# A change to a kernel

A Trainium2 kernel in Tile. Each change is traced through the code before it is run; then its result is given, and at the end why.

## The inputs

From the reference program:

~~~python
D_MODEL = 1024
BATCH = 1
SEQ = 2048
DEPTH = 1
DEC_BATCH = 8
DEC_SEQ = 16
PAST_LEN = 2048
CHUNK = 64
D_A = 1024
D_B = 1024
GMLP_CHUNK = 128
A_GROUPS = 8
A_GROUP_DIM = D_A // A_GROUPS
CONV_WIDTH = 31
CONV_HIST = CONV_WIDTH - 1
EPS = 1e-6
SPLITS = (D_A, 2 * D_A, 3 * D_A, 3 * D_A + D_B, 3 * D_A + 2 * D_B, 3 * D_A + 3 * D_B, 3 * D_A + 3 * D_B + D_MODEL)
IN_COLS = 3 * D_A + 3 * D_B + 2 * D_MODEL
kernel_name = 'streaming_gmlp_conformer_hybrid'
_first_inputs = setup_inputs
_narrow_inputs = setup_inputs
~~~

The reference program's inputs, by name, type and shape:

~~~text
x_prompt: float32 [1, 2048, 1024]
x_sample: float32 [8, 16, 1024]
state_conv: float32 [1, 8, 30, 1024]
c_prompt: float32 [1, 1024]
c_sample: float32 [8, 1024]
w_ada: float32 [1, 1024, 3072]
b_ada: float32 [1, 3072]
norm_g: float32 [1, 1024]
w_in: float32 [1, 1024, 8192]
b_in: float32 [1, 8192]
ln_v_g: float32 [1, 1024]
ln_v_b: float32 [1, 1024]
w_spatial: float32 [1, 8, 128, 128]
b_spatial: float32 [1, 8, 128]
conv_w: float32 [1, 31, 1024]
conv_b: float32 [1, 1024]
ln_c_g: float32 [1, 1024]
ln_c_b: float32 [1, 1024]
w_o_a: float32 [1, 1024, 1024]
w_o_b: float32 [1, 1024, 1024]
w_out: float32 [1, 1024, 1024]
final_g: float32 [1024]
~~~

## The kernel

This version passes the check below. Parts that the changes do not touch are left out, as marked.

~~~python
import heapq
from contextlib import ExitStack
import concourse.bass as bass
import concourse.tile as tile
from concourse import mybir
from concourse._compat import with_exitstack
from concourse.masks import make_identity
F32 = mybir.dt.float32
F32R = mybir.dt.float32r
AF = mybir.ActivationFunctionType
ALU = mybir.AluOpType
PSUM = bass.MemoryType.PSUM
P = 128
D = 1024
KC = D // P
NS = 8
LS = 16
SAMPLE = NS * LS
SEQ = 2048
TAPS = 31
HIST = TAPS - 1
# ... lines 22 to 27 stand in the diff
ADA = [(-3, False, False), (-0.5, True, True), (0.5, False, True), (1.5, False, False)]
XD = -6
DR = -2.8
CONV_RATE = 0.08
CONV_LATE = 4
CONV_FROM = (2, 12, 30)
CONV_STEP = (7, 6.3, 4.2)
GATE_AT = 5
LN_DUE = 0
PREP_DUE = 14
PREP_NB = 1
GROUPS = [(0, 768, 0), (0, 768, 768), (SAMPLE, 512, 1536)]
VC = 256
class Val:
    def __init__(self, plan, tag, shape, dt, name):
        self.plan, self.tag, self.shape, self.dt, self.name = plan, tag, shape, dt, name
        self.t = None
        self.uses = 0
        self.free_at = 0.0
        self.parts = {}
    def __getitem__(self, key):
        return self.t[key]
    def part(self, key):
        if key not in self.parts:
            self.parts[key] = Part(self)
        return self.parts[key]
# ... lines 54 to 58 left out
class Op:
    __slots__ = ("eng", "cost", "fn", "vals", "due", "nb", "step", "func", "n_deps", "users",
                 "ready", "seq", "lat")
class Plan:
# ... lines 63 to 77 left out
    def op(self, eng, cost, fn, reads=(), writes=(), due=0.0, nb=-1, step=None, func=None,
           commute=False, lat=0.0):
        o = Op()
        o.eng, o.cost, o.fn, o.due, o.nb, o.step, o.func = eng, cost, fn, due, nb, step, func
        o.lat = lat
        o.users, o.ready, o.seq = [], 0.0, len(self.ops)
        deps = set()
        vals = set()
        for x in reads:
            p = x if isinstance(x, Part) else x.part(None)
            vals.add(p.val)
            deps.update(p.writers)
            p.readers.append(o)
        for x in writes:
            p = x if isinstance(x, Part) else x.part(None)
            vals.add(p.val)
            if commute and p.commuting and not p.readers:
                p.writers.append(o)
                continue
            deps.update(p.readers)
            deps.update(p.writers)
            p.writers, p.readers, p.commuting = [o], [], commute
        deps.discard(o)
        for d in deps:
            d.users.append(o)
        o.n_deps = len(deps)
        o.vals = list(vals)
        for v in vals:
            v.uses += 1
        self.ops.append(o)
        return o
    def run(self):
# ... lines 110 to 122 left out
        at = 0
# ... lines 124 to 207 left out
def c_dve(n):
    return n / 960.0 + 0.13
def c_dve2(n):
    return n / 1920.0 + 0.13
def c_act(n, fixed=0.15):
    return n / 1200.0 + fixed
# ... lines 214 to 216 left out
def encoder_kernel(ctx: ExitStack, tc: tile.TileContext, xT, hist0, cT, w_ada, w_cols, w_v,
# ... lines 218 to 228 left out
    stp = ctx.enter_context(tc.tile_pool(name="st", bufs=2, space=PSUM))
# ... lines 230 to 242 left out
    def kd(shape, name):
        v = plan.val(None, shape, F32, name)
        v.t = drp.tile(shape, F32, name=name)
        v.uses = 1 << 30
        return v
    uid = [0]
    def slot(name, dt=F32):
        uid[0] += 1
        return plan.val("u", [P, UW], dt, f"{name}_{uid[0]}")
# ... lines 252 to 268 left out
    vec = kv([P, 15 * 8 + 24], "vec")
# ... lines 270 to 276 left out
    V_NORM, V_BIN, V_LVG, V_LVB, V_CB, V_LCG, V_LCB, V_FG, V_ADA = 0, 8, 72, 80, 88, 96, 104, 112, 120
    def col(base, j):
        return vec.t[:, base + j:base + j + 1]
    def dma(out_fn, in_ap, writes, nbytes, due=0.0, nb=-1, reads=(), extra=0.0):
        return op("sp", nbytes / 340e3 + extra, lambda: nc.sync.dma_start(out=out_fn(), in_=in_ap),
                  writes=writes, reads=reads, due=due, nb=nb, lat=2.0)
# ... lines 283 to 285 left out
    step_no = [0]
    def new_step():
        step_no[0] += 1
        return step_no[0]
    dma(lambda: cin.t, cT, [cin], 36 * 1024, due=-9)
    dma(lambda: vec.t, vecs, [vec], 64 * 1024, due=-9)
    op("dve", 0.15, lambda: nc.vector.tensor_scalar(
        vec.t[:, V_ADA + 8:V_ADA + 16], vec.t[:, V_ADA + 8:V_ADA + 16], 1.0, None, op0=ALU.add),
       reads=[vec], writes=[vec], due=-9)
    op("pool", 0.5, lambda: make_identity(nc, ident.t), writes=[ident])
    op("dve", 0.1, lambda: nc.vector.tensor_tensor(fold.t, ident.t[:, :9], ident.t[:, 9:18], op=ALU.add),
       reads=[ident], writes=[fold], due=-9)
    op("pool", 0.3, lambda: nc.gpsimd.memset(ones.t, 1.0), writes=[ones])
    op("act", 0.3, lambda: nc.scalar.activation(ones_r.t, ones.t, AF.Copy), reads=[ones], writes=[ones_r],
       due=-6)
    op("pool", 0.2, lambda: nc.gpsimd.memset(half.t, -0.5), writes=[half])
    op("act", 0.3, lambda: nc.scalar.activation(cin.t, cin.t, AF.Silu), reads=[cin], writes=[cin],
       due=-9, func="silu")
    op("dve", 0.2, lambda: nc.vector.tensor_copy(cr.t[:, :, :9], cin.t), reads=[cin], writes=[cr], due=-9)
    op("dve", 0.2, lambda: nc.vector.tensor_tensor(
        cr.t[:, :, 9:], cin.t, cr.t[:, :, :9].bitcast(F32), op=ALU.subtract), reads=[cin, cr], writes=[cr], due=-9)
    def unit(name):
        uid[0] += 1
        return plan.val("ws", [P, D], F32R, f"{name}{uid[0]}")
    def raw(name):
        uid[0] += 1
        return plan.val("wr", [P, D], F32, f"{name}{uid[0]}")
# ... lines 313 to 321 stand in the diff
        def view(v):
            return v.t[:, :n].rearrange("p (a b) -> p a b", a=shape[0])
        dma(lambda: view(wr), src, [wr], n * P * 4, due=due - 2)
        halved(wr, lambda: wr.t[:, :n], wh, lambda: wh.t[:, :n], wl, lambda: wl.t[:, :n], n, due - 0.8)
        return wh, wl, view
    HB = D // 2
    kept = {}
    def weight_pair(wi, gi, due):
        us = [unit(f"w{i}") for i in range(7)]
        if wi in kept:
            store_ = kept[wi]
            for i, u in enumerate(us):
                op("sp", D * 512 / 340e3, lambda i=i, u=u: nc.sync.dma_start(
                    out=u.t.bitcast(F32), in_=store_.t[:, i, :]), reads=[store_.part(i)], writes=[u],
                   due=due - 2.5 + 0.25 * i, lat=2.0)
            return us
        r1, r2, ss = raw("ra"), raw("rb"), raw("rs")
        for r, i in ((r1, wi), (r2, wi + 1)):
            dma(lambda r=r: r.t, w_cols[i], [r], D * 512, due=due - 3)
        def tt(o, oh, a, ah, b, bh, sign, d):
            op("dve", c_dve(HB), lambda: nc.vector.tensor_tensor(
                o.t[:, oh * HB:oh * HB + HB], a.t[:, ah * HB:ah * HB + HB], b.t[:, bh * HB:bh * HB + HB],
                op=ALU.add if sign > 0 else ALU.subtract), reads=[a, b], writes=[o], due=d)
        d = due - 1.3
        halved(r1, lambda: r1.t, us[0], lambda: us[0].t, us[1], lambda: us[1].t, D, d)
        tt(ss, 1, r2, 0, r2, 1, 1, d)
        tt(ss, 0, ss, 1, r1, 0, -1, d + 0.1)
        halved(ss, lambda: ss.t, us[2], lambda: us[2].t, us[3], lambda: us[3].t, D, d + 0.3)
        tt(r2, 0, r1, 0, r2, 0, -1, d + 0.4)
# ... lines 351 to 361 stand in the diff
        for i, u in enumerate(us):
            op("sp", D * 512 / 340e3, lambda i=i, u=u: nc.sync.dma_start(
                out=store_.t[:, i, :], in_=u.t.bitcast(F32)), reads=[u], writes=[store_.part(i)],
               due=due + 0.25 * i, lat=2.0)
        return us
    AW = 256
    def ada(name, q, at, due, whole):
        ps = bank(f"ada{name}{q}")
        for ks in (range(0, 3), range(3, 6), range(6, 8)):
            m = len(ks) * AW
            w = slot("wa")
            dma(lambda w=w, m=m: w.t[:, :m], w_ada[:, at + ks[0] * AW:at + ks[0] * AW + m], [w], m * P * 4, due=due)
            if whole:
                def mm4(w=w, ks=ks):
                    for z, k in enumerate(ks):
                        nc.tensor.matmul(ps.t[:9, :AW], cin.t[:, k, :], w.t[:, z * AW:(z + 1) * AW],
                                         start=(k == 0), stop=(k == KC - 1))
                op("pe", len(ks) * 0.43, mm4, reads=[w, cin], writes=[ps], due=due)
                continue
            wh, wl = slot("wah", F32R), slot("wal", F32R)
            op("act", c_act(m, 0.1), lambda w=w, wh=wh, m=m: nc.scalar.activation(
                wh.t[:, :m], w.t[:, :m], AF.Copy), reads=[w], writes=[wh], due=due)
            op("dve", c_dve(m), lambda w=w, wh=wh, wl=wl, m=m: nc.vector.tensor_tensor(
                wl.t[:, :m], w.t[:, :m], wh.t[:, :m].bitcast(F32), op=ALU.subtract),
               reads=[w, wh], writes=[wl], due=due)
            def mm(wh=wh, wl=wl, ks=ks):
                for z, k in enumerate(ks):
                    for i, x in enumerate((wh, wl)):
                        nc.tensor.matmul(ps.t[:18, :AW], cr.t[:, k, :], x.t[:, z * AW:(z + 1) * AW],
                                         start=(k == 0 and i == 0), stop=(k == KC - 1 and i == 1))
            op("pe", len(ks) * 0.22, mm, reads=[wh, wl, cr], writes=[ps], due=due)
        a = slot("ada")
        rows = 9 if whole else 18
        op("act", 0.35, lambda: nc.scalar.activation(a.t[:rows, :AW], ps.t[:rows, :AW], AF.Copy),
           reads=[ps], writes=[a], due=due)
        def tr():
            for i in range(2):
                nc.tensor.matmul(ps.t[:, AW + 9 * i:AW + 9 * i + 9], a.t[:rows, i * P:(i + 1) * P], fold.t[:rows, :],
# ... lines 400 to 421 left out
    def rstd(ps, nt, due, name, scale=1.0 / D):
# ... lines 423 to 430 left out
    def over_partitions(hi, lo, cuts, due, name, scale=1.0):
# ... lines 432 to 442 left out
    def spread(r, nt, cuts, due, name, direct=False):
# ... lines 444 to 468 left out
    def both(v):
        return [v.part(0), v.part(1)]
    def split(src, n, due, name):
        hi, lo = slot(f"{name}h", F32R), slot(f"{name}l", F32R)
# ... lines 473 to 478 left out
    def product(wi, acts, cuts, name):
        st = new_step()
        wh, wl, _ = weight(w_cols[wi].rearrange("p (k c) -> p k c", k=KC), (KC, P), st, name)
        ps = pair(name)
        state = {"n": 0}
        for k in range(KC):
            hi, lo = acts[k][:2]
            reads = acts[k][2] if len(acts[k]) > 2 else [hi, lo]
            def mm(k=k, hi=hi, lo=lo):
                first, last = state["n"] == 0, state["n"] == KC - 1
                state["n"] += 1
                ks = slice(k * P, (k + 1) * P)
                for i, (a, b) in enumerate(((wh, hi), (wh, lo), (wl, hi))):
                    for z, (c0, cw_) in enumerate(cuts):
                        nc.tensor.matmul(ps.t[:, z, :cw_], a.t[:, ks], b.t[:, c0:c0 + cw_],
                                         start=first and i == 0, stop=last and i == 2)
            op("pe", 3 * len(cuts) * c_mm(cuts[0][1]), mm, reads=[wh, wl, *reads], writes=[ps], due=st + k * 0.1,
               step=st, commute=True)
        return ps, st
    def p2(v, nh):
        return v.t[:, :2 * nh].rearrange("p (a b) -> p a b", a=2)
    def halves(n):
        return [(0, n // 2), (n // 2, n // 2)]
    def strassen(wi, bias, gi, hx, n, name, func=None, table=None, off=0):
        nh = n // 2
        st = new_step()
        st2 = new_step()
        x1h, x1l, x2h, x2l, x3h, x3l, x4 = weight_pair(wi, gi, st)
# ... lines 507 to 511 left out
        def prod(wn, xn, acc, part, first, step, due):
            wh, wl, ho, lo_ = W[wn]
            xs = [hx[xn, k] for k in range(4)]
            def mm():
                for k in range(4):
                    hi, lo, xo, _ = xs[k]
# ... lines 518 to 526 left out
        def snap(i, z, due, f=AF.Identity, t=None):
            op("act", c_act(nh, 0.28), lambda: nc.scalar.activation(half(i, z), B(), f, bias=col(bias, i)),
               reads=[bk, vec], writes=[out[i].part(z)], due=due, func=t)
# ... lines 530 to 537 left out
        op("dve", c_dve(nh), lambda: nc.vector.tensor_tensor(half(1, 1), C(), half(1, 1), op=ALU.add),
# ... lines 539 to 541 left out
        op("dve", c_dve(n), lambda: nc.vector.tensor_tensor(
            out[0].t[:, off:off + n].rearrange("p (a b) -> p a b", a=2), ac.t[:, :, :nh],
            out[0].t[:, off:off + n].rearrange("p (a b) -> p a b", a=2), op=ALU.add),
           reads=[pa, pc, *both(out[0])], writes=both(out[0]), due=st2 + 1)
        snap(1, 0, st2 + 1, func or AF.Identity, table)
        if func:
            op("act", c_act(nh), lambda: nc.scalar.activation(half(1, 1), half(1, 1), func),
               reads=[out[1].part(1)], writes=[out[1].part(1)], due=st2 + 1, func=table)
            op("act", c_act(n), lambda: nc.scalar.activation(
                out[0].t[:, off:off + n], out[0].t[:, off:off + n], func),
               reads=both(out[0]), writes=both(out[0]), due=st2 + 1.1, func=table)
        return out, st2
    away = {(x, j): kd([P, UW], f"away_{x}{j}") for x in ("ya", "ma", "gb", "mb", "dw", "g", "gs") for j in range(KC)}
    def put(x, j, v, n, due, parts_=None, off=0):
        a = away[x, j]
        op("sp", n * 512 / 340e3, lambda: nc.sync.dma_start(out=a.t[:, :n], in_=v.t[:, off:off + n]),
           reads=parts_ or [v], writes=[a], due=due, lat=2.0)
    def get(x, j, n, due, nb):
        a, v = away[x, j], slot(f"{x}b")
        op("sp", n * 512 / 340e3, lambda: nc.sync.dma_start(out=v.t[:, :n], in_=a.t[:, :n]),
           reads=[a], writes=[v], due=due, nb=nb, lat=2.0)
        return v
    def segments(gi, b0, bn):
        ns, npr, p0 = GROUPS[gi]
        out = []
        if b0 < ns:
            out.append((0, b0, min(bn, ns - b0)))
        if b0 + bn > ns:
            a = max(b0, ns)
            out.append((a - b0, SAMPLE + p0 + a - ns, b0 + bn - a))
        return out
    def load_x(k, gi, b0, bn, due, nb):
        x = slot(f"x{k}")
        def go():
            for o, c, m in segments(gi, b0, bn):
                nc.sync.dma_start(out=x.t[:, o:o + m], in_=xT[k * P:(k + 1) * P, c:c + m])
        op("sp", bn * 512 / 340e3, go, writes=[x], due=due, nb=nb, lat=2.0)
        return x
    class H:
# ... lines 581 to 585 left out
        def parts(self, k, halves_=(0, 1)):
            keys = (self.first if 0 in halves_ else []) + (["pb"] if 1 in halves_ else [])
            return [v.part(x) for v in (self.hi[k], self.lo[k]) for x in keys]
    def prepare(gi, due, nb, dr=None):
        ns, npr, _ = GROUPS[gi]
# ... lines 591 to 606 left out
        for k in range(KC):
            x = xs[k]
            dk = due + k * 0.1 if nb >= 0 else ADA[k // 2][0] + 0.05
            hi, lo = h.hi[k], h.lo[k]
# ... lines 611 to 638 left out
    def combined(h, due):
        n, nh = h.n, h.nh
# ... lines 641 to 676 left out
        def place(d):
# ... lines 678 to 680 left out
    W_U, W_GA, W_GLA, W_GLB, W_GB, W_MA, W_MB, W_OA, W_OB, W_OUT = (8 * i for i in range(10))
    B_U, B_GA, B_GLA, B_GLB, B_GB, B_MA, B_MB = (V_BIN + 8 * i for i in (0, 2, 3, 4, 5, 6, 7))
# ... lines 683 to 685 left out
    def mixing_setup():
# ... lines 687 to 692 left out
        for h in range(2):
# ... lines 694 to 697 left out
            for i in range(4):
                j = 4 * h + i
                op("dve", 0.27, lambda i=i, j=j, ps=ps: nc.vector.scalar_tensor_tensor(
                    mix.t[:, j, :], ps.t[:, i * P:(i + 1) * P], col(V_LVB, j), mix.t[:, j, :],
                    op0=ALU.mult, op1=ALU.add), reads=[ps, mix, vec], writes=[mix.part(j)], due=7)
    def sample_blocks(due):
        blocks = [slot("wmsA"), slot("wmsB")]
        for b, (j0, nj) in zip(blocks, ((0, 6), (6, 2))):
            op("pool", 1.0, lambda b=b, nj=nj: nc.gpsimd.memset(b.t[:, :nj * P], 0.0), writes=[b], due=due)
            for s in range(NS):
                op("sp", 0.2, lambda b=b, s=s, j0=j0, nj=nj: nc.sync.dma_start(
                    out=b.t[s * LS:(s + 1) * LS, :nj * P].rearrange("p (j q) -> p j q", q=P)[
                        :, :, s * LS:(s + 1) * LS],
                    in_=wsT[:LS, j0:j0 + nj, :LS]), reads=[b], writes=[b.part(s)], due=due, lat=2.0)
# ... lines 712 to 715 left out
    def group(gi, h, prep_next):
        ns, npr, p0 = GROUPS[gi]
        n = ns + npr
        nt, nh = n // P, n // 2
        last = gi == len(GROUPS) - 1
        cuts = halves(n)
        s0 = step_no[0]
        ssum = slot("dsum")
        goff = ns - HIST if ns else 0
        def conv_rows(j, g, gs, sta):
            gb2 = both(g)
            if gi == 0:
                op("pool", 0.2, lambda: nc.gpsimd.memset(g.t[:, :HIST], 0.0), writes=[g.part("h")], due=sta + 2)
            else:
                op("act", 0.2, lambda: nc.scalar.activation(
                    g.t[:, goff:goff + HIST], hist[gi - 1].t[:, j, :], AF.Copy),
                   reads=[hist[gi - 1].part(j)] + ([gs.part("b")] if ns else []), writes=[g.part("h")],
                   due=sta + 2)
            op("act", 0.2, lambda: nc.scalar.activation(
                hist[gi].t[:, j, :], g.t[:, goff + npr:goff + npr + HIST], AF.Copy), reads=gb2,
               writes=[hist[gi].part(j)], due=sta + 3)
            put("g", j, g, npr + HIST, sta + 3, [g.part("h"), *gb2], goff)
            if ns:
                put("gs", j, gs, NS * SW, sta + 3, [gs.part("h"), gs.part("b")])
        def conv(j, at):
            g = get("g", j, npr + HIST, at - 0.5, int(at) - 3)
            if ns:
                gs = get("gs", j, NS * SW, at - 0.5, int(at) - 3)
                g3 = lambda: gs.t[:, :NS * SW].rearrange("p (s l) -> p s l", l=SW)
            dw = slot(f"dw{j}")
            op("act", c_act(npr, 0.28), lambda: nc.scalar.activation(
                dw.t[:, ns:n], g.t[:, :npr], AF.Identity, bias=col(V_CB, j), scale=cw.t[:, j, 0:1]),
               reads=[g, cw, vec], writes=[dw.part("p")], due=at)
            if ns:
                op("act", c_act(ns, 0.28), lambda: nc.scalar.activation(
                    dw.t[:, :ns].rearrange("p (s l) -> p s l", l=LS), g3()[:, :, :LS], AF.Identity,
                    bias=col(V_CB, j), scale=cw.t[:, j, 0:1]), reads=[gs, cw, vec],
                   writes=[dw.part("s")], due=at)
            for q in range(1, TAPS):
                d = at + CONV_LATE + q * CONV_RATE
                if ns:
                    op("dve", c_dve(ns), lambda q=q: nc.vector.scalar_tensor_tensor(
                        dw.t[:, :ns].rearrange("p (s l) -> p s l", l=LS), g3()[:, :, q:q + LS],
                        cw.t[:, j, q:q + 1], dw.t[:, :ns].rearrange("p (s l) -> p s l", l=LS),
                        op0=ALU.mult, op1=ALU.add), reads=[gs, cw], writes=[dw.part("s")], due=d)
                op("dve", c_dve(npr), lambda q=q: nc.vector.scalar_tensor_tensor(
                    dw.t[:, ns:n], g.t[:, q:q + npr], cw.t[:, j, q:q + 1], dw.t[:, ns:n],
                    op0=ALU.mult, op1=ALU.add), reads=[g, cw], writes=[dw.part("p")], due=d)
            dp = [dw.part("p"), dw.part("s")] if ns else [dw.part("p")]
            d = at + CONV_LATE + TAPS * CONV_RATE
            if j == 0:
                op("act", c_act(n), lambda: nc.scalar.activation(ssum.t[:, :n], dw.t[:, :n], AF.Copy),
                   reads=dp, writes=[ssum], due=at)
            else:
                op("dve", c_dve(n), lambda: nc.vector.tensor_tensor(
                    ssum.t[:, :n], ssum.t[:, :n], dw.t[:, :n], op=ALU.add),
                   reads=[ssum, *dp], writes=[ssum], due=d)
            put("dw", j, dw, n, d, dp)
        def glu_plain(j):
            psb, stb = product(W_GLB + j, hall, cuts, f"glb{gi}_{j}")
            sig = slot(f"sg{j}")
            op("act", c_act(n), lambda: nc.scalar.activation(
                p2(sig, nh), psb.t[:, :, :nh], AF.Sigmoid, bias=col(B_GLB, j)), reads=[psb, vec], writes=[sig],
               due=stb + 1.5, func="sigmoid")
            psa, sta = product(W_GLA + j, hall, cuts, f"gla{gi}_{j}")
            g = slot(f"g{j}")
            op("dve", c_dve(n), lambda: nc.vector.scalar_tensor_tensor(
                g.t[:, HIST:HIST + n].rearrange("p (a b) -> p a b", a=2), psa.t[:, :, :nh],
                col(B_GLA, j), p2(sig, nh), op0=ALU.add, op1=ALU.mult),
               reads=[psa, sig, vec], writes=both(g), due=sta + 1.5)
            conv_rows(j, g, None, sta)
        def glu(q):
            sgs, _ = block(W_GLB, B_GLB, q, "glb", AF.Sigmoid, "sigmoid")
            gs_, sta = block(W_GLA, B_GLA, q, "gla", off=0 if ns else HIST)
            for i in range(2):
                j = 2 * q + i
                g, sig = gs_[i], sgs[i]
                gb2 = both(g)
                gsf = g3 = None
                if ns:
                    gs = slot(f"gs{j}")
                    gsf = [gs.part("h"), gs.part("b")]
                    def g3(gs=gs):
                        return gs.t[:, :NS * SW].rearrange("p (s l) -> p s l", l=SW)
                    dma(lambda gs=gs: gs.t[:, :NS * SW], hist0[j], gsf, P * NS * SW * 4, due=sta - 1)
                    op("dve", c_dve(ns), lambda g3=g3, g=g, sig=sig: nc.vector.tensor_tensor(
                        g3()[:, :, HIST:], g.t[:, :ns].rearrange("p (s l) -> p s l", l=LS),
                        sig.t[:, :ns].rearrange("p (s l) -> p s l", l=LS), op=ALU.mult),
                       reads=[*gb2, *both(sig)], writes=[gs.part("b")], due=sta + 1.5)
                    store(ncs[j], lambda gs=gs: gs.t[:, :NS * SW], gsf, P * NS * SW * 4, sta + 20)
                op("dve", c_dve(npr), lambda g=g, sig=sig: nc.vector.tensor_tensor(
                    g.t[:, goff + HIST:goff + HIST + npr], g.t[:, goff + HIST:goff + HIST + npr],
                    sig.t[:, ns:n], op=ALU.mult), reads=[*gb2, *both(sig)], writes=gb2, due=sta + 1.5)
                conv_rows(j, g, gs if ns else None, sta)
        if gi == 0:
            hall = [(h.hi[k], h.lo[k], h.parts(k)) for k in range(KC)]
            for j in range(KC):
                glu_plain(j)
                conv(j, s0 + CONV_FROM[gi] + CONV_STEP[gi] * j)
        hx, place = combined(h, step_no[0] + (4 if gi == 0 else 1))
        blocks = sample_blocks(step_no[0] + 2) if ns else None
        bvA, bvB = slot("bvA"), slot("bvB")
        dma(lambda: bvA.t[:, :768], bv_row[:, 0:768].to_broadcast([P, 768]), [bvA], 768 * P * 4, due=step_no[0] - 0.5, nb=step_no[0] - 4)
        dma(lambda: bvB.t[:, :256], bv_row[:, 768:].to_broadcast([P, 256]), [bvB], 256 * P * 4, due=step_no[0] + 4, nb=step_no[0] - 4)
        trips = [list(range(t, min(t + 3, nt))) for t in range(0, nt, 3)]
        stats = [small(f"vst{i}") for i in range((nt + 1) // 2)]
        vt = []
        for c in range(D // VC):
            c0 = c * VC
            ws_ = []
            for kb in range(2):
                src = w_v[kb * HB:(kb + 1) * HB, c0:c0 + VC].rearrange("(k p) c -> p k c", p=P)
                ws_.append(weight(src, (4, VC), step_no[0] + 1, "v"))
            row = []
            bsrc, boff = (bvB, 0) if c == 3 else (bvA, c0)
            for ti, ts in enumerate(trips):
                st = new_step()
                ps = pair(f"v{gi}_{c}_{ti}")
                m = len(ts)
                for i, t in enumerate(ts):
                    def mm(i=i, t=t, ps=ps, ws_=ws_):
                        o = ps.t.rearrange("p a b -> p (a b)")[:, i * VC:(i + 1) * VC]
                        sl = slice(t * P, (t + 1) * P)
                        for k in range(KC):
                            wh, wl, view = ws_[k // 4]
                            for z, (a, b) in enumerate(((h.hi[k], wh), (h.lo[k], wh), (h.hi[k], wl))):
# ... lines 842 to 881 left out
        for c in range(4):
            for ti, ts in enumerate(trips):
                v = vt[c][ti]
                for i, t in enumerate(ts):
                    op("act", c_act(VC, 0.28), lambda v=v, i=i, t=t: nc.scalar.activation(
                        v.t[:, i * VC:(i + 1) * VC], v.t[:, i * VC:(i + 1) * VC], AF.Identity,
                        bias=rv.t[:, 8 + t:9 + t], scale=rv.t[:, t:t + 1]), reads=[rv, v],
                       writes=[v.part(i)], due=dst_ + 0.5 + c)
        if ns:
            for c in range(4):
                v = vt[c][0]
                c0 = c * VC
                gb_, o_ = slot("lvg"), slot("vo")
                op("sp", 1.2, lambda gb_=gb_, c0=c0: nc.sync.dma_start(
                    out=gb_.t[:, :2 * VC].rearrange("p (a b) -> p a b", a=2),
                    in_=lnv_rows[:, c0:c0 + VC].unsqueeze(0).to_broadcast([P, 2, VC])),
                   writes=[gb_], due=dst_ + 4 + c, nb=s0 + 8, lat=2.0)
                op("dve", c_dve(VC), lambda v=v, gb_=gb_, o_=o_: nc.vector.tensor_tensor(
                    o_.t[:, :VC], v.t[:, :VC], gb_.t[:, :VC], op=ALU.mult), reads=[v.part(0), gb_],
                   writes=[o_], due=dst_ + 4 + c)
                op("dve", c_dve(VC), lambda gb_=gb_, o_=o_: nc.vector.tensor_tensor(
                    o_.t[:, :VC], o_.t[:, :VC], gb_.t[:, VC:2 * VC], op=ALU.add), reads=[o_, gb_],
                   writes=[o_], due=dst_ + 4 + c)
                store(vout[:, c0:c0 + VC], lambda o_=o_: o_.t[:, :VC], [o_], VC * 512, dst_ + 5 + c)
        def block(base, bias, q, name, func=None, table=None, off=0):
            return strassen(base + 2 * q, bias + 2 * q, gi, hx, n, f"{name}{q}", func, table, off)
        prods = [None] * KC
        def mixed(j):
            st = new_step()
            c, off = j // 2, (j % 2) * P
            ps = pair(f"s{gi}_{j}")
            def mm():
                flat_ = ps.t.rearrange("p a b -> p (a b)")
                for t in range(nt):
                    v = vt[c][t // 3]
                    b = (t % 3) * VC + off
                    if ns and t == 0:
                        blk, jj = (blocks[0], j) if j < 6 else (blocks[1], j - 6)
                        rhs = blk.t[:, jj * P:(jj + 1) * P]
                    else:
                        rhs = wm.t[:, j, :]
                    nc.tensor.matmul(flat_[:, t * P:(t + 1) * P], v.t[:, b:b + P], rhs, start=True, stop=True)
            reads = [wm] + [vt[c][t // 3].part(t % 3) for t in range(nt)] + (blocks if ns else [])
            op("pe", nt * 0.217, mm, reads=reads, writes=[ps], due=st, step=st)
            r = slot(f"r{j}")
            flat = lambda: ps.t.rearrange("p a b -> p (a b)")
            if ns:
                op("dve", c_dve(ns), lambda: nc.vector.scalar_tensor_tensor(
                    r.t[:, :ns].rearrange("p (s l) -> p s l", l=LS),
                    flat()[:, :ns].rearrange("p (s l) -> p s l", l=LS), col(V_LVG, j),
                    mix.t[:, j, :LS].unsqueeze(1).to_broadcast([P, NS, LS]), op0=ALU.mult, op1=ALU.add),
                   reads=[ps, mix.part(j), vec], writes=[r], due=st + 1.5, commute=True)
            op("dve", c_dve(npr), lambda: nc.vector.scalar_tensor_tensor(
                r.t[:, ns:n].rearrange("p (t q) -> p t q", q=P),
                flat()[:, ns:n].rearrange("p (t q) -> p t q", q=P), col(V_LVG, j),
                mix.t[:, j, :].unsqueeze(1).to_broadcast([P, npr // P, P]), op0=ALU.mult, op1=ALU.add),
               reads=[ps, mix.part(j), vec], writes=[r], due=st + 1.5, commute=True)
            pr = prods[j]
            op("dve", c_dve(n), lambda: nc.vector.tensor_tensor(
                pr.t[:, :n], pr.t[:, :n], r.t[:, :n], op=ALU.mult), reads=[*both(pr), r], writes=both(pr), due=st + 2)
            put("ya", j, pr, n, st + 2.5, both(pr))
        def glus():
            for q in range(4):
                glu(q)
                for j in (2 * q, 2 * q + 1):
                    conv(j, s0 + CONV_FROM[gi] + CONV_STEP[gi] * j)
        if gi == 1:
            glus()
        for q in range(4):
            gu, _ = block(W_U, B_U, q, "u", AF.Gelu_apprx_tanh, "gelu")
            sg, stg = block(W_GA, B_GA, q, "ga", AF.Silu, "silu")
            for i in range(2):
                op("dve", c_dve(n), lambda a=gu[i], b=sg[i]: nc.vector.tensor_tensor(
                    a.t[:, :n], a.t[:, :n], b.t[:, :n], op=ALU.mult), reads=both(gu[i]) + both(sg[i]),
                   writes=both(gu[i]), due=stg + 2)
                prods[2 * q + i] = gu[i]
            if q:
                mixed(2 * q - 2)
                mixed(2 * q - 1)
        def gate_away(base, bias, q, x, func, table):
            o, st = block(base, bias, q, x, func, table)
            for i in range(2):
                put(x, 2 * q + i, o[i], n, st + 2.5, both(o[i]))
        mixed(KC - 2)
        mixed(KC - 1)
        if gi == 2:
            glus()
        for q in range(4):
            gate_away(W_MA, B_MA, q, "ma", AF.Sigmoid, "sigmoid")
            gate_away(W_MB, B_MB, q, "mb", AF.Sigmoid, "sigmoid")
            gate_away(W_GB, B_GB, q, "gb", AF.Silu, "silu")
        sA = step_no[0]
        ya = [split(get("ya", k, n, sA - 2 + k * 0.1, sA - 3), n, sA - 0.5 + k * 0.1, f"ya{k}") for k in range(KC)]
        ma = []
        for j in range(KC):
            ps, st = product(W_OA + j, ya, cuts, f"oa{gi}_{j}")
            m = get("ma", j, n, st, st - 1)
            op("dve", c_dve(n), lambda m=m, ps=ps: nc.vector.tensor_tensor(
                p2(m, nh), ps.t[:, :, :nh], p2(m, nh), op=ALU.mult), reads=[ps, m],
               writes=[m], due=st + 1.5)
            ma.append(m)
        dl = sA + LN_DUE
        dws = [get("dw", j, n, dl + 1 + j * 0.1, s0 + 30) for j in range(KC)]
        dparts = [[d] for d in dws]
        mb_ = over_partitions(*split(ssum, n, dl, "dm"), cuts, dl + 1, "dm", 1.0 / D)
        qs = slot("dq")
        for j in range(KC):
            op("dve", c_dve(n), lambda j=j: nc.vector.tensor_tensor(
                dws[j].t[:, :n], dws[j].t[:, :n], mb_.t[:, :n], op=ALU.subtract),
               reads=both(mb_) + dparts[j], writes=dparts[j], due=dl + 2 + j * 0.1)
            sq = qs if j == 0 else slot("dsq")
            op("act", c_act(n), lambda j=j, sq=sq: nc.scalar.activation(
# ... lines 994 to 1000 left out
        for j in range(KC):
            dw = dws[j]
# ... lines 1003 to 1025 left out
        for oc in ([(0, 384)], [(384, 256)]) if last else (cuts,):
            b0, bn = oc[0][0], sum(w for _, w in oc)
# ... lines 1028 to 1030 left out
            for j in range(KC):
                ps, st = product(W_OUT + j, ms, oc, f"out{gi}_{b0}_{j}")
                x = load_x(j, gi, b0, bn, st, st - 1)
                gate = mods["gate"]
                if nsr:
                    op("dve", c_dve(ns), lambda j=j, ps=ps: nc.vector.tensor_tensor(
                        ps.t[:, 0, :ns].rearrange("p (s l) -> p s l", l=LS),
                        ps.t[:, 0, :ns].rearrange("p (s l) -> p s l", l=LS),
                        gate.t[:, j, 1:].unsqueeze(2).to_broadcast([P, NS, LS]), op=ALU.mult),
                       reads=[ps, gate.part(j)], writes=[ps], due=st + 1.4)
                    op("dve", c_dve(ns), lambda x=x, ps=ps: nc.vector.tensor_tensor(
                        x.t[:, :ns], ps.t[:, 0, :ns], x.t[:, :ns], op=ALU.add), reads=[ps, x],
                       writes=[x], due=st + 1.5)
                    op("dve", c_dve(bn - ns), lambda j=j, x=x, ps=ps, bn=bn: nc.vector.scalar_tensor_tensor(
                        x.t[:, ns:bn], ps.t[:, 0, ns:bn], gate.t[:, j, 0:1], x.t[:, ns:bn],
                        op0=ALU.mult, op1=ALU.add), reads=[ps, x, gate.part(j)], writes=[x], due=st + 1.5)
                else:
                    op("dve", c_dve(bn), lambda j=j, x=x, ps=ps, m=len(oc), bw=bw, bn=bn:
                       nc.vector.scalar_tensor_tensor(
                           x.t[:, :bn].rearrange("p (a b) -> p a b", a=m), ps.t[:, :m, :bw], gate.t[:, j, 0:1],
                           x.t[:, :bn].rearrange("p (a b) -> p a b", a=m), op0=ALU.mult, op1=ALU.add),
                       reads=[ps, x, gate.part(j)], writes=[x], due=st + 1.5)
                sq = acc if j == 0 else slot("ysq")
                op("act", c_act(bn), lambda x=x, sq=sq, bn=bn: nc.scalar.activation(
                    sq.t[:, :bn], x.t[:, :bn], AF.Square), reads=[x], writes=[sq], due=st + 2)
                if j:
                    op("dve", c_dve(bn), lambda sq=sq, acc=acc, bn=bn: nc.vector.tensor_tensor(
# ... lines 1058 to 1064 stand in the diff
            r = spread(rstd(colsum(acc, bt, df, "ys"), bt, df, "yr"), bt, local, df, "y", direct=end)
            for j in range(KC):
# ... lines 1067 to 1073 stand in the diff
                op("sp", bn * 512 / 340e3, out_y, reads=[y], due=df + 2, lat=2.0)
        if last:
            store(ncp, lambda: hist[gi].t, [hist[gi].part(j) for j in range(KC)], 120 * 1024, df)
        return nxt
    for q in range(4):
        due, scale_whole, shift_whole = ADA[q]
        ada("scale", q, 4 * q * D, due, scale_whole)
        ada("shift", q, (4 * q + 2) * D, due, shift_whole)
    h = prepare(0, due=0, nb=-1, dr=DR)
    mixing_setup()
    for q in range(4):
        ada("gate", q, (16 + 2 * q) * D, GATE_AT + q, False)
    for gi in range(len(GROUPS)):
        def prep_next(s, gi=gi):
            if gi + 1 == len(GROUPS):
                return None
            return prepare(gi + 1, due=s + PREP_DUE, nb=s + PREP_NB)
        h = group(gi, h, prep_next)
    plan.run()
def kernel(x_prompt, x_sample, state_conv, c_prompt, c_sample, w_ada, b_ada, norm_g,
           w_in, b_in, ln_v_g, ln_v_b, w_spatial, b_spatial, conv_w, conv_b,
           ln_c_g, ln_c_b, w_o_a, w_o_b, w_out, final_g):
    import numpy as np
    import concourse.bacc as bacc
    from concourse.bass_utils import run_bass_kernel_spmd
    def blocked(w):
        w = np.asarray(w)
        return w.reshape(KC, P, -1, P).transpose(2, 1, 0, 3).reshape(-1, P, D)
# ... lines 1102 to 1104 left out
    cols = np.concatenate([w_in0[:, :D], w_in0[:, 2 * D:]], axis=1)
    a4 = np.asarray(w_ada)[0].reshape(KC, P, 3, 4, 256)
    arrays = {
        "xT": np.concatenate([np.asarray(x_sample).reshape(SAMPLE, D), np.asarray(x_prompt)[0]], 0).T,
# ... lines 1109 to 1143 left out
~~~

## The check

Each version is built for the chip and then run in the instruction-level simulator with its race detector on. The run must end, and the outputs must be finite and agree with the reference within bounds. A version can fail by a data race, a semaphore race, a deadlock, NaN or inf, wrong values, a read of memory that it has not written, or a refusal by the build. The simulator fills memory that was never written with NaN and refuses most reads of bytes that still belong to an earlier tile. Tile gives a tile its slot at its first write; tiles of one tag take their slots in the order in which the code first writes them, while other ready work may be reordered; a deadlock over slots is found when the kernel is built.

## Change 1, to the kernel above

~~~diff
--- before.py
+++ after.py
@@ -22,6 +22,8 @@
 EPS = 1e-6
 SW = HIST + LS
 UW = 800
+C_ADD = 1.2
+L_ADD = 3.8
 NSLOT = 47
 NRAW = 5
 NUNIT = 9
@@ -313,9 +315,10 @@
     def halved(src, src_ap, hi, hi_ap, lo, lo_ap, n, due):
         op("act", c_act(n, 0.1), lambda: nc.scalar.activation(hi_ap(), src_ap(), AF.Copy),
            reads=[src], writes=[hi], due=due)
-        op("dve", c_dve(n), lambda: nc.vector.tensor_tensor(
-            lo_ap(), src_ap(), hi_ap().bitcast(F32), op=ALU.subtract),
-           reads=[src, hi], writes=[lo], due=due + 0.1)
+        op("act", c_act(n, 0.1), lambda: nc.scalar.activation(lo_ap(), hi_ap().bitcast(F32), AF.Copy, scale=-1.0),
+           reads=[hi], writes=[lo], due=due + 0.05)
+        op("pool", C_ADD, lambda: nc.gpsimd.dma_start(out=lo_ap().bitcast(F32), in_=src_ap(), accum_op=ALU.add),
+           reads=[src], writes=[lo], due=due + 0.1, lat=L_ADD)
     def weight(src, shape, due, name):
         n = shape[0] * shape[1]
         wr, wh, wl = raw("wr"), unit("wh"), unit("wl")
@@ -351,11 +354,7 @@
         halved(r2, lambda: r2.t, us[4], lambda: us[4].t, us[5], lambda: us[5].t, D, d + 0.7)
         tt(r1, 1, r1, 1, ss, 0, -1, d + 0.8)
         x4 = us[6]
-        op("act", c_act(HB, 0.1), lambda: nc.scalar.activation(x4.t[:, :HB], r1.t[:, HB:], AF.Copy),
-           reads=[r1], writes=[x4], due=d + 1.1)
-        op("dve", c_dve(HB), lambda: nc.vector.tensor_tensor(
-            x4.t[:, HB:], r1.t[:, HB:], x4.t[:, :HB].bitcast(F32), op=ALU.subtract),
-           reads=[r1, x4], writes=[x4], due=d + 1.2)
+        halved(r1, lambda: r1.t[:, HB:], x4.part(0), lambda: x4.t[:, :HB], x4.part(1), lambda: x4.t[:, HB:], HB, d + 1.1)
         if gi + 1 == len(GROUPS):
             return us
         store_ = kept[wi] = kd([P, 7, D], f"kept{wi}")
@@ -1058,7 +1057,7 @@
                         acc.t[:, :bn], acc.t[:, :bn], sq.t[:, :bn], op=ALU.add), reads=[acc, sq], writes=[acc],
                        due=st + 2)
                 ys.append(x)
-            df = step_no[0] + 3
+            df = step_no[0] + (3 if last else 0.6)
             bt = bn // P
             local = [(c - b0, w) for c, w in oc]
             end = last and b0 + bn == n
@@ -1067,7 +1066,7 @@
                 y = ys[j]
                 op("dve", c_dve(bn), lambda y=y, j=j, r=r, bn=bn: nc.vector.scalar_tensor_tensor(
                     y.t[:, :bn], y.t[:, :bn], col(V_FG, j), r.t[:, :bn], op0=ALU.mult, op1=ALU.mult),
-                   reads=[y, vec] + [r.part(i) for i in range(len(oc))], writes=[y], due=df + (1 if b0 + bn == n else 4))
+                   reads=[y, vec] + [r.part(i) for i in range(len(oc))], writes=[y], due=df + (4 if last and b0 + bn < n else 1))
                 def out_y(y=y, j=j, b0=b0, bn=bn):
                     for o, c, m in segments(gi, b0, bn):
                         nc.sync.dma_start(out=yT[j * P:(j + 1) * P, c:c + m], in_=y.t[:, o:o + m])
~~~

### Trace

1. The diff, hunk by hunk.
 - Constants `C_ADD` and `L_ADD` appear, used as planning costs.
 - `halved`: the DVE subtract becomes an ACT copy of `-hi` into `lo`, then a GpSimd accumulating DMA of `src` into `lo`. It touches the raw tiles (`wr`), the unit tiles (`ws`), and the ACT and GpSimd queues.
 - `x4` in `weight_pair`: two ops with `writes=[x4]` become one `halved` call on `x4.part(0)` and `x4.part(1)`.
 - `df` falls from `step_no[0] + 3` to `+ 0.6` for groups that are not last.
 - The due of the output multiply changes its condition.

2. Arithmetic of `halved`. ACT writes `lo = -hi`; the DMA then gives `lo = src - hi`. `hi` is already rounded, so its negation is exact in F32R. The residual is what DVE formed before, except that the DMA leaves it as float32 bits. The reload `out=u.t.bitcast(F32)` also fills units by DMA through a float32 view, but with values rounded earlier. Any loss from reading this small term as F32R is second order. Values close.

3. Is the accumulating DMA legal? The Trainium skill's DMA page ties accumulate to SWDGE, and `nc.gpsimd.dma_start` is that path. Both sides are float32 (`lo_ap().bitcast(F32)` and a raw F32 tile), so there is no cast. Both lie in SBUF with 128 partitions; a row is 4096 bytes, or 2048 for `x4`. No destination element is named twice. Legal.

4. Can another access land between the accumulate's read and its write? The same page warns that an accumulate needs a wait on any earlier access to its bytes. In the plan, the ACT op writes `lo` and the pool op writes `lo`, so `deps.update(p.writers)` orders them. Tile then puts a semaphore between ACT and the DMA because their bytes overlap. For `weight`, and for `us[0..5]`, `hi` and `lo` are whole Vals, so later `reads=[u]` finds the ACT copy of a `hi` unit, or the pool op of a `lo` unit, in `part(None).writers`. Those uses are ordered.

5. `src` reuse. `tt(r1, 1, r1, 1, ss, 0, -1, ...)` writes `r1` while the first `halved` reads it by DMA. The pool op has `reads=[src]`, so it stands in `r1.part(None).readers`, and the later write collects it. The same holds for `r2` and `ss`.

6. `x4` through the planner. `op` maps each argument by `p = x if isinstance(x, Part) else x.part(None)`. `Val.part` makes a separate Part per key, held in `self.parts[key]`. In the old code both writers used `writes=[x4]`, that is `part(None)`. Now:
 - ACT copy: writes `part(0)`.
 - ACT negate: reads `part(0)`, writes `part(1)`.
 - pool DMA: reads `r1`, writes `part(1)`.
 Nothing writes `x4.part(None)` on this path.

7. Who reads `x4`? The printed loop `for i, u in enumerate(us)` adds a store with `reads=[u], writes=[store_.part(i)]`. For i = 6, `u` is `x4`, a Val, so the read goes to `part(None)`, whose `writers` list is empty. `store_.part(6)` is new: no writers and no readers. So `deps` is empty and `n_deps = 0`. By comparison, the store for i = 0 depends on the copy into `us[0]`, and i = 1 on the pool DMA into `us[1]`.

8. Does something link the parts? In `op`, only `p.writers` and `p.readers` of the named Part are consulted; the shared `p.val` goes to `vals` and `v.uses` only. Class `Part` is among the omitted lines. The printed code names parts one by one wherever it wrote parts: `both(pr)`, `[gs.part("h"), gs.part("b")]`, `v.part(0)` for `vout`, `hist[gi].part(j) for j in range(KC)`. That fits unlinked parts. The suspicion stays open toward failure.

9. First trip, `wi = W_U`, group 0: `kept` is empty and `gi + 1 = 1`, so the stores are planned. The `x4` writers sit at dues `due - 0.2`, `due - 0.15` and `due - 0.1`. They follow two loads, the `halved` of `r1`, three `tt` ops and the final `tt`; the pool link in that chain is modelled with latency 3.8. The store sits at `due + 1.5` on SP but has no earlier op to wait for. It counts as ready from the start. The run loop is omitted, so its exact pick is unseen.

10. Can Tile repair it? Tile orders accesses in the order the plan emits them. If the store comes out first, Tile sees a read of a tile nobody has written, and the later ACT write becomes a WAR after it. A store emitted between negate and accumulate would save `-hi` in the second half of the kept copy, and groups that reload it would be wrong. The product on `x4` has the same exposure if it names `x4` whole; its `reads` line is omitted. The reload path writes `u` whole, which suits a whole read. In group 2 for a fresh weight, `return us` skips the store.

11. Remaining hunks. `df` and the output multiply's due change no dependency; `reads=[y, vec] + [r.part(i) ...]` is kept. These close.

12. Forecast. The certain flaw is a missing plan edge from the writers of `x4` to its store, and perhaps to its matmul. On schedules that fill an idle SP, the store precedes the first write, a read of unwritten memory. A store or matmul between the two writes of `lo` would give wrong values instead. A pass requires the plan's emission order to keep the store late. The expected first failure is a read of `x4` before it is written.

Verdict before the run: it reads memory that it has not written, or goes out of bounds (chance of passing: 27 in 100).

### Result

The version read memory that it had not written, or went out of bounds.

~~~text
RuntimeError: Attempt to read data for sbuf tensor w6327_2635 (id: 304) accessed memory that's potentially conflicting with
  - wl311_2270 (line 184, id: 287)
~~~

## Trying a fix

Step 7 found this fault. `w6327_2635` (id 304) is a seventh unit, `x4`, read while its slot still belonged to `wl311_2270` (id 287). The repair must put both halves' writers on the whole Val, which the store's `reads=[u]` names.

~~~diff
--- before.py
+++ after.py
@@ -355,5 +355,5 @@
         tt(r1, 1, r1, 1, ss, 0, -1, d + 0.8)
         x4 = us[6]
-        halved(r1, lambda: r1.t[:, HB:], x4.part(0), lambda: x4.t[:, :HB], x4.part(1), lambda: x4.t[:, HB:], HB, d + 1.1)
+        halved(r1, lambda: r1.t[:, HB:], x4, lambda: x4.t[:, :HB], x4, lambda: x4.t[:, HB:], HB, d + 1.1)
         if gi + 1 == len(GROUPS):
             return us
~~~

The copy, the negation and the accumulating DMA now form one chain on `x4.part(None)`, and `reads=[u]` collects its last writer, so neither the store nor a product that names `x4` whole can be emitted early. `deps.discard(o)` covers the negation's read and write of the same Part. No tile or byte is added. The new edges move the emission order, so a slot deadlock, or a fault of the accumulating DMA that this read hid, remains possible. Chance of passing: 77 in 100.

The patched version passed the check.

The run confirms that no read of `x4` now precedes its writes; the patched version was not run on a chip. It does not show which read came first, nor prove the other hunks one by one. The patch cures the fault and gives up no part of the change. "The repair must put both halves' writers on the whole Val" is false: the store could name both parts instead, as could any product that reads `x4` whole, if the reload, which now has `writes=[u]`, also named both parts.

## Why change 1 failed

The rule comes from the code: `op` collects dependencies only from the `Part` named, and a bare `Val` means `x.part(None)`. In the kernel before the change, both ops carried `writes=[x4]`, which protected the same store loop.

A chip would be harmed too (not run): the read would take another weight's bytes into the kept copy or a product, since the program has no order that makes it wait.

The trace in hindsight. The forecast was right, by the real cause. Steps 6 and 7 decided it.

Step 2, "but with values rounded earlier", is false after the change: `us[1]`, `us[3]`, `us[5]` and the second half of `x4` hold the accumulate's float32 result.

Step 5, "The same holds for `r2` and `ss`", is false: `weight_pair` writes `r1` again after its first `halved`, but it writes neither `r2` nor `ss` after theirs.

Step 8, "names parts one by one wherever it wrote parts", is false: `sample_blocks` writes `b.part(s)`, and `mixed` reads `blocks` whole (lines 712 to 715, which may join the parts, are left out).

The recounted dues hold: writers at due - 0.2, - 0.15 and - 0.1, store at due + 1.5. The result supports unlinked parts, which step 8 left open because `Part` is omitted. Whether the store or a matmul read first stays open. Step 10's read between negate and accumulate is the same missing edge; the patched version has the edge.

To carry over. When a change moves a buffer's writers from the whole value to named parts in a planner that tracks each part separately, check that every later read or write of those bytes names those parts, or is ordered after their writers in another way.
